# A change to a kernel

A Trainium2 kernel in raw Bass. Each change is traced through the code before it is run; then its result is given, and at the end why.

## The inputs

From the reference program:

~~~python
D_MODEL = 1024
BATCH = 1
SEQ = 512
DEPTH = 1
D_CONV = D_MODEL
CONV_WIDTH = 3
MLA_HEADS = 8
QK_NOPE = 128
QK_ROPE = 64
V_HEAD = 128
Q_LORA = 256
KV_LORA = 128
ROPE_THETA = 10000.0
Q_BLOCK = 128
MEM_LEN = 256
MEM_HEADS = 4
MEM_HEAD_DIM = D_MODEL // MEM_HEADS
N_EXPERTS = 16
EXPERT_FF = 1024
CAPACITY_FACTOR = 2
EPS = 1e-6
IN_COLS = 3 * D_CONV + Q_LORA + KV_LORA + QK_ROPE + 2 * D_MODEL
CHUNK = 64
N_META = 16
POOL_WIDTH = 512
POOL_GROUPS = 4
POOL_GROUP_DIM = POOL_WIDTH // POOL_GROUPS
POOL_WINDOWS = (2, 4, 8, 16)
GLA_HEADS = 4
GLA_DK = 64
GLA_DV = 128
GLA_KEY = GLA_HEADS * GLA_DK
GLA_VAL = GLA_HEADS * GLA_DV
GLA_GATE_RANK = 16
GLA_TAU = 16.0
D_FF = 4 * D_MODEL
IN_SIZES = (POOL_WIDTH, GLA_KEY, GLA_KEY, GLA_VAL, GLA_VAL, GLA_GATE_RANK, D_MODEL, D_MODEL)
N_IN = sum(IN_SIZES)
IN_SPLITS = [int(s) for s in np.cumsum(IN_SIZES)[:-1]]
_drawn_inputs = setup_inputs
def setup_inputs(seed=0):
    out = dict(first_inputs(seed))
    for name, value in second_inputs(seed + 1).items():
        if name != "x":
            out[name + "_2"] = value
    return out
def setup_inputs(seed=0):
    import zlib
    import numpy as np
    out = dict(_drawn_inputs(seed))
    spreads = {}
    factors = {'conv_b': 3.412,
     'q_norm_g': 8.0,
     'kv_norm_g': 8.0,
     'b_gate': 6.712,
     'norm_mem_g': 8.0,
     'norm_memkv_g': 8.0,
     'norm_moe_g': 3.392,
     'b_gate_2': 4.665,
     'gla_norm_2': 4.116}
    for name, (base, spread) in spreads.items():
        noise = np.random.default_rng([zlib.crc32(name.encode()), seed]).standard_normal(out[name].shape)
        drawn = base * np.exp(spread * noise) if base else spread * noise
        out[name] = __import__('jax').numpy.asarray(drawn.astype(out[name].dtype))
    for name, factor in factors.items():
        out[name] = (out[name] * factor).astype(out[name].dtype)
    return out
~~~

## The kernel

This version passes the check below. Parts that the changes do not touch are left out, as marked.

~~~python
from contextlib import ExitStack
import concourse.bass as bass
from concourse import mybir
import numpy as np
F32 = mybir.dt.float32
F32R = mybir.dt.float32r
I32 = mybir.dt.int32
ALU = mybir.AluOpType
ACT = mybir.ActivationFunctionType
AX_X = mybir.AxisListType.X
P = 128
D = 1024
KT = D // P
S = 512
TT = S // P
# ... lines 16 to 21 left out
QKH = NOPE + ROPE
PAIRS = HEADS // 2
# ... lines 24 to 30 stand in the diff
META = 16
CHUNK = 64
LK = 64
# ... lines 34 to 41 left out
_at = 0
for _name, _n in VEC_SIZES:
# ... lines 44 to 54 left out
_at = 0
for _name, _n in STREAM:
    U0[_name] = _at
# ... lines 58 to 64 stand in the diff
def cuts(g):
    return [(0, 1), (1, 2)] if g in HALVES else [(0, 2)]
# ... lines 67 to 74 left out
X_BASE = {"mem": 0, "moe": KT, "fin1": KT + KT * EPAIRS}
X_BASE["mix2"] = X_BASE["fin1"] + KT
# ... lines 77 to 88 stand in the diff
for _name in (["v0", "v1", "vm0", "v2", "v3", "vm1"]
              + [f"a{i}" for i in range(8)] + [f"r{i}" for i in range(4)]
              + [f"ga{i}" for i in range(8)] + [f"gb{i}" for i in range(8)]):
    Z[_name] = len(Z) + 1
OGN = {_name: _i + 1 for _i, _name in enumerate(
# ... lines 94 to 106 left out
class Marks:
    def __init__(self, sem):
        self.sem, self.count, self.at = sem, 0, {}
        self.tile, self.banks = None, {}
    def mark(self, ins, label):
        ins.then_inc(self.sem, 1)
        self.banks[label] = self.tile
        self.count += 1
        self.at[label] = self.count
def build(nc, t, out):
    with ExitStack() as ctx:
# ... lines 118 to 120 left out
        def place(name, shape, dtype, offset):
            return nc.alloc_sbuf_tensor_at(name, shape, dtype, offset=offset)
        at = [base]
        def fixed(name, shape, dtype=F32):
# ... lines 125 to 135 left out
        ones = fixed("ones", [P, P])
# ... lines 137 to 141 left out
        sq = fixed("sq", [P, 4, S])
# ... lines 143 to 159 left out
        R = at[0]
        assert R + 124 * 1024 <= base + size, (R, base + size)
        K = 1024
# ... lines 163 to 217 left out
        ew_c = place("ew_c", [P, 4, 8 * UC], F32, R)
# ... lines 219 to 226 stand in the diff
        HN = place("HN", [P, 3, S], F32, R + 108 * K)
        r_fin1 = place("r_fin1", [P, S], F32, R + 114 * K)
        sq_fin1 = place("sq_fin1", [P, 4, S], F32, R + 116 * K)
        HF = place("HF", [P, KT, S], F32, R + 64 * K)
        XG = place("XG", [P, KT, P], F32, R + 96 * K)
        AT = place("AT", [P, KT, P], F32, R + 100 * K)
# ... lines 233 to 241 stand in the diff
        m8 = place("m8", [EXPERTS, 8], F32, R + 107 * K + 288)
        affr = place("affr", [P, TT, EPAIRS, 3], F32, R + 107 * K + 320)
        SG = place("SG", [P, D], F32, t_at)
# ... lines 245 to 257 left out
        def second(name, shape, dtype=F32):
# ... lines 259 to 267 left out
        v2 = second("v2", [P, TT, 512])
# ... lines 269 to 291 left out
        ST = [place("ST0", [P, 8, P], F32, t_at), place("ST1", [P, 8, P], F32, std_at)]
# ... lines 293 to 301 left out
        bank = [ctx.enter_context(nc.psum_tensor(f"bank{i}", [P, S], F32)) for i in range(8)]
        def sem(name):
            return ctx.enter_context(nc.semaphore(name))
# ... lines 305 to 314 left out
        pe_done = sem("pe_done")
        act_step = sem("act_step")
        dve_step = sem("dve_step")
        sq_ready = sem("sq_ready")
        acc_ready = sem("acc_ready")
        std_ready = sem("std_ready")
        hn_ready = sem("hn_ready")
# ... lines 322 to 355 left out
        m_hi_ready = sem("m_hi_ready")
# ... lines 357 to 363 stand in the diff
        mem_lo_ready = sem("mem_lo_ready")
# ... lines 365 to 372 left out
        mpt_1 = sem("mpt_1")
# ... lines 374 to 380 stand in the diff
        aff_ready = sem("aff_ready")
# ... lines 382 to 384 left out
        oh_ready = sem("oh_ready")
        affr_ready = sem("affr_ready")
        xt_ready = sem("xt_ready")
# ... lines 388 to 392 left out
        xg_ready = sem("xg_ready")
# ... lines 394 to 420 left out
        st_ready = sem("st_ready")
        og_sq_ready = sem("og_sq_ready")
        og_std_ready = sem("og_std_ready")
        og_n_ready = sem("og_n_ready")
# ... lines 425 to 438 left out
        chunk_hi_ready = sem("chunk_hi_ready")
        chunk_lo_ready = sem("chunk_lo_ready")
        edges_set = sem("edges_set")
        marks = Marks(pe_done)
        def memsq(k):
            return sq[:, k // 2, (k % 2) * MEM:(k % 2 + 1) * MEM]
# ... lines 445 to 498 left out
        def gate_banks(p):
# ... lines 500 to 505 stand in the diff
            tt, c = 2 * (n % 2), S + 256 * (n // 2 - 2)
# ... lines 507 to 519 left out
        def _(pe):
# ... lines 521 to 523 left out
            def tile(free):
                b = n_tile[0] % NB
                n_tile[0] += 1
                if pending[b] is not None:
                    pe.wait_ge(*pending[b])
                pending[b] = free
                marks.tile = bank[b]
                return bank[b]
# ... lines 532 to 543 left out
            def dense_tiles(u, name, m0, n, rhs, free, kt=8, ready=None, first=0, count=2):
# ... lines 545 to 553 left out
                marks.at[("unit", u)] = marks.at[(name, m0 + count - 1)]
            def norm_sums(name, o=bank[4]):
# ... lines 556 to 570 stand in the diff
            pe.wait_ge(consts_in, 16 * N_CONST)
            pe.wait_ge(meta_act_ready, 1)
            for k in range(KT):
                ins = pe.matmul(bank[5][:, 0:META], ones[:, :], meta_sq[:, k, :], start=(k == 0), stop=(k == KT - 1))
# ... lines 575 to 765 left out
                dense_tiles(U0["glog"] + i, "glog", 2 * i, S, H, lambda m: (gate_ready, m + 1))
# ... lines 767 to 774 stand in the diff
            M = [MM_hi, MM_lo]
            for i in range(4):
                dense_tiles(U0["memkv"] + i, "mk", 2 * i, MEM, M, lambda m: (mkv_ready, m + 1),
# ... lines 778 to 829 left out
            mem_turn(2)
# ... lines 831 to 859 stand in the diff
                    mark(ins, ("tk", at + j))
            n = NORMS.index("moe")
            def token_sums(j):
                for tt in range(TT):
                    ins = pe.matmul(bank[4][:, tt:tt + 1], sq[:, j, tt * P:(tt + 1) * P], ones[:, 0:1],
                                    start=(j == 0 and tt == 0), stop=(j == 1 and tt == TT - 1))
                return ins
# ... lines 867 to 873 stand in the diff
                o = tile((x_ready, 8 + 6 + i + 1))
                for k in range(KT):
# ... lines 876 to 895 stand in the diff
            token_major(6, 2, 6)
            idle(bank[7], 4)
            pe.wait_ge(aff_ready, 1)
            marks.tile = bank[6]
# ... lines 900 to 909 stand in the diff
            for tt in range(TT):
# ... lines 911 to 917 stand in the diff
                      start=True, stop=False)
            for s in range(1, TT):
# ... lines 920 to 926 stand in the diff
                if p >= 2:
                    pe.wait_ge(x_ready, 8 * (p - 2) + 16 + KT)
                for tt in range(TT):
                    ins = pe.matmul(bank[6][:, 0:3], OH[:, tt, :].bitcast(F32), affr[:, tt, p, :],
# ... lines 931 to 936 left out
            def gather(p, cs):
                for c in cs:
                    half, tt = divmod(c, TT)
                    if c == 0:
# ... lines 941 to 965 stand in the diff
                mark(ins, ("xg", p, half))
# ... lines 967 to 991 left out
            def scatter(p, ms):
                for m in ms:
# ... lines 994 to 1000 left out
                    for part in (YO_hi, YO_lo):
                        ins = pe.matmul(o[:, :], part[:, m * P:(m + 1) * P], OT[:, p % 2, :],
                                        start=(part is YO_hi), stop=(part is YO_lo))
# ... lines 1004 to 1017 stand in the diff
                        slot_turn(p)
# ... lines 1019 to 1089 left out
            for half in range(2):
# ... lines 1091 to 1096 left out
                if half == 0:
                    pe.wait_ge(x_ready, x0 + 5)
                    pe.wait_ge(acc_ready, ACC_AT["mix2"] + 6)
# ... lines 1100 to 1146 left out
            pe.wait_ge(std_ready, NORMS.index("fin1") + 1)
# ... lines 1148 to 1152 left out
            def level(l):
# ... lines 1154 to 1156 left out
                for j in range(4):
# ... lines 1158 to 1161 left out
                    for i in range(4):
                        cp, hp = 2 * (j // 2) + i // 2, i % 2
# ... lines 1164 to 1191 left out
            def update(c):
                o = tile((st_ready, 4 * (c + 1) + 4))
                r = slice(0, META) if c < 0 else slice((c % 2) * CHUNK, (c % 2 + 1) * CHUNK)
                for hp in range(2):
                    kk = KDM[r, hp * P:(hp + 1) * P] if c < 0 else KDT[r, c // 2, hp * P:(hp + 1) * P]
                    vv = VMT[r, hp * 256:(hp + 1) * 256] if c < 0 else v2[r, c // 2, hp * 256:(hp + 1) * 256]
# ... lines 1198 to 1218 stand in the diff
                for h in hs:
# ... lines 1220 to 1225 left out
            def head_roots(hs):
                for h in hs:
                    pe.wait_ge(og_n_ready, OGN[f"r{h}"])
                    if h == 3:
                        pe.wait_ge(og_n_ready, OGN["n0"])
# ... lines 1231 to 1318 left out
            def unit_one(g, u):
# ... lines 1320 to 1328 left out
                if s == 1:
                    pe.wait_ge(std_ready, NORMS.index("ffn") + 1)
# ... lines 1331 to 1366 left out
            def final_sums(half):
                pe.wait_ge(std_ready, n + half)
                for j in range(2):
                    if j:
                        pe.wait_ge(sq_ready, 8 * n + KT * half + KT)
                    else:
                        pe.wait_ge(acc_ready, ACC_AT["fin2"] + 6 * half + 6)
# ... lines 1374 to 1405 left out
        def done(eng, label):
            eng.wait_ge(pe_done, marks.at[label])
            return marks.banks.get(label)
        @block.scalar
        def _(act):
# ... lines 1411 to 1461 left out
            for m, src in enumerate([cqn[:, 0, :], cqn[:, 1, :], ckvn[:, :]]):
                act.activation(sq[:, m, :], src, ACT.Square).then_inc(lat_sq_ready, 1)
# ... lines 1464 to 1556 left out
            for k in range(KT):
                act.activation(memsq(k), memx[:, k, :], ACT.Square).then_inc(mem_sq_ready, 1)
# ... lines 1559 to 1626 left out
            def token_major(ns):
# ... lines 1628 to 1635 stand in the diff
            token_major((4, 5))
            squares("moe", (7,))
            done(act, ("ss", NORMS.index("moe"), KT - 1))
# ... lines 1639 to 1642 left out
            def chunk(p, c):
# ... lines 1644 to 1650 left out
                act.activation(chunk_hi[c % 3][:, :], TK[:, tt, half * S:(half + 1) * S], ACT.Copy).then_inc(chunk_hi_ready, 1)
            def gathered(p):
                done(act, ("at", p - 1, 1))
                for c in range(2 * TT):
                    if c == 6:
                        done(act, ("gather", p, 3))
                        act.activation(SG[:, 0:S], bank[4][:, :], ACT.Copy).then_inc(xt_ready, 1)
                    chunk(p, c)
                done(act, ("gather", p, 7))
                act.activation(SG[:, S:2 * S], bank[5][:, :], ACT.Copy).then_inc(xt_ready, 1)
            def featured(p):
                for half in range(2):
# ... lines 1663 to 1672 stand in the diff
                for half in range(2):
                    act.activation(SG[:, half * S:(half + 1) * S], gate_banks(p)[half][:, :], ACT.Silu,
# ... lines 1675 to 1702 left out
            for m in range(KT):
                act.wait_ge(x_ready, X_BASE["fin1"] + m + 1)
                act.activation(U_hi[:, m, META:TOK], X[:, m, :], ACT.Copy, scale=g12[:, m:m + 1]).then_inc(u_hi_ready, 1)
                act.activation(sqw[:, m, :], X[:, m, :], ACT.Square, scale=wq[:, m:m + 1]).then_inc(sq_ready, 1)
# ... lines 1707 to 1713 left out
            def normalised(ms):
                for m in ms:
                    act.wait_ge(hn_ready, 24 + m + 1)
# ... lines 1717 to 1777 left out
            act.activation(de[:, :, :], B2[:, :, META + CHUNK - 1:TOK:CHUNK], ACT.Exp).then_inc(qe_exp, 1)
# ... lines 1779 to 1791 left out
            def head_his(hs):
                for h in hs:
                    act.wait_ge(og_n_ready, OGN[f"n{h}"])
# ... lines 1795 to 1827 left out
            for i in range(4):
# ... lines 1829 to 1834 left out
                for j, m in enumerate((2 * i + 1, 2 * i)):
                    act.wait_ge(hn_ready, n + j + 1)
                    act.activation(C_hi[:, m, :], T[:, m % 2, :], ACT.Copy).then_inc(h_hi_ready, 1)
                act.wait_ge(hn_ready, n + 3)
# ... lines 1839 to 1891 left out
            for half in range(2):
                c = token_half(half)
                for m in range(KT):
                    if m >= 4:
                        act.wait_ge(acc_ready, ACC_AT["fin2"] + 6 * half + m - 3)
                    act.wait_ge(x_ready, X_BASE["fin2"] + KT * half + m + 1)
                    act.activation(sq[:, (m - 1) % 3 + 1 if m else 0, c], X[:, m, c], ACT.Square).then_inc(sq_ready, 1)
# ... lines 1899 to 1902 left out
        def _(dve):
            steps = [0]
            def link(ins):
                steps[0] += 1
                ins.then_inc(dve_step, 1)
                dve.wait_ge(dve_step, steps[0])
            def rest(dst, src, hi_part):
                return dve.tensor_tensor(out=dst, in0=src, in1=hi_part.bitcast(F32), op=ALU.subtract)
# ... lines 1911 to 1919 stand in the diff
                    s = sq_of(name)
                    dve.tensor_tensor(out=s[:, 0, :], in0=s[:, 0, :], in1=s[:, (m - 1) % 3 + 1, :],
                                      op=ALU.add).then_inc(acc_ready, 1)
# ... lines 1923 to 1929 left out
            def h_lo(name, m):
                k = SPLIT_NORMS.index(name)
                dve.wait_ge(h_hi_ready, 8 * k + m + 1)
                rest(H_lo[:, m, :], T[:, m % 2, :], H_hi[:, m, :]).then_inc(h_lo_ready, 1)
# ... lines 1934 to 1941 left out
            dve.memset(ones[:, :], 1.0).then_inc(ones_set, 1)
# ... lines 1943 to 1978 left out
            rest(meta_lo[:, :, :], meta[:, :, :], meta_hi[:, :, :]).then_inc(meta_dve_ready, 1)
            dve.wait_ge(edges_set, 1)
            split_lo(U0["lat"] + 3)
            for i in range(4):
# ... lines 1983 to 1990 left out
                for m in (2 * i, 2 * i + 1):
# ... lines 1992 to 2002 left out
                    dve.scalar_tensor_tensor(out=y, in0=v[:, 2:S + 2], scalar=vec("conv_w", 16 + m), in1=y,
                                             op0=ALU.mult, op1=ALU.add).then_inc(conv_y_ready, 1)
# ... lines 2005 to 2011 left out
                for m in (2 * i, 2 * i + 1):
                    dve.wait_ge(c_hi_ready, m + 1)
                    rest(C_lo[:, m, :], T[:, m % 2, :], C_hi[:, m, :]).then_inc(c_lo_ready, 1)
# ... lines 2015 to 2020 left out
            def rope(src, dst, o, s, hi, lo):
# ... lines 2022 to 2025 left out
                rest(lo, dst, hi).then_inc(s, 1)
# ... lines 2027 to 2031 left out
            rest(cqn_lo[:, :, :], cqn[:, :, :], cqn_hi[:, :, :]).then_inc(lat_ready, 1)
            def query_weight(t):
                dve.wait_ge(stage_in, 80 * t + 80)
                link(dve.tensor_copy(uq_hi[:, :, :], uq_w[:, :, :]))
                rest(uq_lo[:, :, :], uq_w[:, :, :], uq_hi[:, :, :]).then_inc(lat_ready, 1)
            query_weight(0)
            def queries(t, h):
                dve.wait_ge(qk_hi_ready, 4 * t + 2 * h + 1)
                rest(qn_lo[:, h, :], marks.banks[("q", t, h)][:, :], qn_hi[:, h, :]).then_inc(qk_lo_ready, 1)
            def keys(t, h):
                dve.wait_ge(qk_hi_ready, 4 * t + 2 * h + 2)
                rest(kn_lo[:, h, :], marks.banks[("k", t, h)][:, :], kn_hi[:, h, :]).then_inc(qk_lo_ready, 1)
# ... lines 2044 to 2110 left out
                gated(2 * t + 1)
# ... lines 2112 to 2126 stand in the diff
                    link(dve.tensor_tensor(out=G2[:, m, :], in0=o[:, :], in1=G2[:, m, :], op=ALU.mult))
                    dve.tensor_tensor(out=G1[:, m, :], in0=G1[:, m, :], in1=G2[:, m, :], op=ALU.add)\
                       .then_inc(m_ready, 1)
                for m in (2 * i, 2 * i + 1):
                    dve.wait_ge(m_hi_ready, m + 1)
                    rest(H_lo[:, m, :], G1[:, m, :], H_hi[:, m, :]).then_inc(m_lo_ready, 1)
# ... lines 2133 to 2135 left out
            for k in range(KT):
                dve.scalar_tensor_tensor(out=memx[:, k, :], in0=memx[:, k, :], scalar=vec("norm_memkv_g", k),
                                         in1=rstd[:, 0:MEM], op0=ALU.mult, op1=ALU.mult).then_inc(mem_n_ready, 1)
            for i in range(4):
                for k in (2 * i, 2 * i + 1):
                    dve.wait_ge(mem_hi_ready, k + 1)
                    rest(MM_lo[:, k, :], memx[:, k, :], MM_hi[:, k, :]).then_inc(mem_lo_ready, 1)
                for m in (2 * i, 2 * i + 1):
                    o = done(dve, ("mix_out", m))
                    dve.tensor_tensor(out=X[:, m, :], in0=o[:, :], in1=X[:, m, :], op=ALU.add).then_inc(x_ready, 1)
# ... lines 2146 to 2148 left out
            for i in range(8):
                split_lo(U0["memkv"] + i + 2)
                for j in range(2):
# ... lines 2152 to 2157 left out
                    rest(lo, o[:, 0:UC], hi).then_inc(mkv_ready, 1)
# ... lines 2159 to 2162 left out
            for i in range(4):
                for m in (2 * i, 2 * i + 1):
                    dve.wait_ge(mq_hi_ready, m + 1)
                    rest(mq_lo[:, m, :], marks.banks[("mq", m)][:, :], mq_hi[:, m, :]).then_inc(mq_ready, 1)
# ... lines 2167 to 2180 left out
            def mem_turned(h):
                for j in range(2):
                    dve.wait_ge(mpt_0, 2 * h + j + 1)
                    rest(mpt_lo[:, h % 2, j, :], marks.banks[("mpt", h, j)][:, :], mpt_hi[:, h % 2, j, :]).then_inc(mpt_1, 1)
            def mem_valued(h):
                for i in range(2):
                    dve.wait_ge(mo_hi_ready, 2 * h + i + 1)
                    o = marks.banks[("mpv", h, i)]
                    rest(H_lo[:, 2 * h + i, :], o[:, :], H_hi[:, 2 * h + i, :]).then_inc(mo_lo_ready, 1)
# ... lines 2190 to 2199 left out
            mem_valued(2)
# ... lines 2201 to 2214 stand in the diff
                    dve.tensor_scalar(HF[:, m, :], X[:, m, :], vec("norm_moe_g", m), None, ALU.mult).then_inc(hn_ready, 1)
                    if 2 <= m < 7:
                        accumulate("moe", (m - 1,))
# ... lines 2218 to 2220 left out
            dve.wait_ge(std_ready, NORMS.index("moe") + 1)
# ... lines 2222 to 2231 left out
            link(dve.reciprocal(ri[:, 0:TT], sm[:, 0:TT]))
# ... lines 2233 to 2239 stand in the diff
               .then_inc(affr_ready, 1)
            left = done(dve, "aff_t")[0:EXPERTS, :]
# ... lines 2242 to 2253 left out
            dve.tensor_tensor(out=pos[:, :, 0:EXPERTS], in0=o[:, 0:TT * EXPERTS].rearrange("p (a b) -> p a b", a=TT),
                              in1=picked[:, :, :], op=ALU.mult).then_inc(pos_ready, 1)
# ... lines 2256 to 2262 stand in the diff
                                  op=ALU.is_equal).then_inc(oh_ready, 1)
# ... lines 2264 to 2271 left out
            def residual(p):
                for m in range(KT):
                    o = done(dve, ("scatter", p, m))
                    dve.tensor_tensor(out=X[:, m, :], in0=o[:, :], in1=X[:, m, :], op=ALU.add).then_inc(x_ready, 1)
# ... lines 2276 to 2282 stand in the diff
            routed(0)
            for p in range(EPAIRS):
# ... lines 2285 to 2297 left out
                else:
# ... lines 2299 to 2301 left out
                    dve.tensor_scalar(wq, wq, EPS, 1.0 / D, ALU.add, ALU.mult).then_inc(wq_ready, 1)
# ... lines 2303 to 2309 left out
            def weighted(m):
                dve.wait_ge(sq_ready, 8 * NORMS.index("mix2") + m + 1)
                if m >= 4:
                    dve.wait_ge(acc_ready, ACC_AT["mix2"] + m - 3)
                dve.tensor_tensor(out=sqw[:, m % 2, :], in0=sqw[:, m % 2, :], in1=sqw[:, m, :], op=ALU.add).then_inc(acc_ready, 1)
# ... lines 2315 to 2319 left out
            for m in range(KT):
                o = done(dve, ("scatter", EPAIRS - 1, m))
                dve.tensor_tensor(out=X[:, m, :], in0=o[:, :], in1=X[:, m, :], op=ALU.add).then_inc(x_ready, 1)
# ... lines 2323 to 2332 left out
            dve.wait_ge(std_ready, NORMS.index("mix2") + 1)
# ... lines 2334 to 2348 left out
            def normalised(m):
                if m >= 3:
                    dve.wait_ge(h_lo_ready, 16 + m - 2)
                dve.scalar_tensor_tensor(out=HN[:, m % 3, :], in0=X[:, m, :], scalar=g12[:, m:m + 1],
                                         in1=s_tok[:, META:TOK], op0=ALU.mult, op1=ALU.mult).then_inc(hn_ready, 1)
            def normalised_lo(m):
                dve.wait_ge(h_hi_ready, 16 + m + 1)
                rest(H2_lo[:, m, META:TOK], HN[:, m % 3, :], H2_hi[:, m, META:TOK]).then_inc(h_lo_ready, 1)
# ... lines 2357 to 2373 left out
            for i in range(2):
                o = done(dve, ("z", i))
                dve.tensor_scalar(ZB[:, i, META:TOK], o[:, :], vec("b_gate_2", i), None, ALU.add).then_inc(zb_ready, 1)
# ... lines 2377 to 2416 left out
                norm_tile("fin1", "norm_final_g", m, X[:, m, :], x_ready)
# ... lines 2418 to 2578 left out
            for i in range(4):
# ... lines 2580 to 2603 left out
                for j, m in enumerate((2 * i + 1, 2 * i)):
                    dve.wait_ge(h_hi_ready, 8 * k + 3 * i + j + 1)
                    rest(C_lo[:, m, :], T[:, m % 2, :], C_hi[:, m, :]).then_inc(h_lo_ready, 1)
                dve.wait_ge(h_hi_ready, 8 * k + 3 * i + 3)
                rest(TR_lo[:, :, i, :], TR_sums[:, :, i, :], TR_hi[:, :, i, :]).then_inc(h_lo_ready, 1)
# ... lines 2609 to 2632 left out
            def hidden_lo(s):
                for j in range(2):
                    dve.wait_ge(ff_hi_ready, 2 * s + j + 1)
                    f = FF[s // 4 % 2]
                    rest(f[1][:, 2 * (s % 4) + j, :], hidden_of(s)[:, j, :], f[0][:, 2 * (s % 4) + j, :]).then_inc(ff_lo_ready, 1)
# ... lines 2638 to 2644 left out
            def second_out(g, m):
# ... lines 2646 to 2648 left out
                dve.tensor_tensor(out=X[:, m, :], in0=ffo[:, m % 2, :], in1=X[:, m, :], op=ALU.add).then_inc(x_ready, 1)
# ... lines 2650 to 2679 left out
            def final_squares(half, ms):
                c = token_half(half)
                for m in ms:
                    dve.wait_ge(sq_ready, 8 * NORMS.index("fin2") + KT * half + m + 1)
                    if m > 1:
                        dve.wait_ge(acc_ready, ACC_AT["fin2"] + 6 * half + m - 1)
                    dve.tensor_tensor(out=sq[:, 0, c], in0=sq[:, 0, c], in1=sq[:, (m - 1) % 3 + 1, c],
                                      op=ALU.add).then_inc(acc_ready, 1)
            def final_rstd(half):
                dve.wait_ge(std_ready, NORMS.index("fin2") + half + 1)
# ... lines 2690 to 2720 left out
        def _(sp):
# ... lines 2722 to 2736 left out
            first = dense(raw[:, 0, :])
# ... lines 2738 to 2777 left out
            sp.dma_start(memx[:, :, :], t["memT"].rearrange("(k p) s -> p k s", p=P)).then_inc(mem_in, 16)
# ... lines 2779 to 2785 stand in the diff
            matrix("memq", t["w_mem_q"], 4)
# ... lines 2787 to 2789 left out
            def expert_load(g, a, b):
                p, w, q, e = g // EUNITS, g % EUNITS // 4, g % 4 // 2, g % 2
                dst = expert_slot(g, a, b).rearrange("p q n -> p (q n)")
                src = experts[w][2 * p + e, q][:, a * 8 * UC:b * 8 * UC]
                if g >= ESLOTS:
                    o = g - ESLOTS
                    done(sp, ("mu", o // EUNITS, o % EUNITS // 4, 2 * (o % 4 // 2) + b - 1))
                sp.dma_start(dst, src).then_inc(ew_in[LANDED[(g, a)][0]], 16)
# ... lines 2798 to 2804 stand in the diff
            done(sp, ("mem_out", KT - 1))
            for g in (4, 5, 6, 7):
# ... lines 2807 to 2814 stand in the diff
                elif HALVES.index(g) % 2 == 0:
                    for a in range(2):
                        for e in range(2):
                            expert_load(g + e, a, a + 1)
# ... lines 2819 to 2824 left out
            sp.wait_ge(x_ready, X_BASE["fin1"] + KT)
# ... lines 2826 to 2859 left out
def constants():
    c = {"ident": np.eye(P, dtype=np.float32)}
    c["slot_ids"] = np.tile(np.arange(1, CAP + 1, dtype=np.float32), (P, 1))
    half = ROPE // 2
    rot = np.zeros((P, P), np.float32)
    for b in range(0, P, ROPE):
        for i in range(half):
            rot[b + half + i, b + i] = -1.0
# ... lines 2868 to 2874 stand in the diff
    reset = np.ones(TOK, np.float32)
    reset[0] = 0.0
    reset[META::CHUNK] = 0.0
# ... lines 2878 to 2887 left out
_WEIGHTS = ["w_in", "w_conv_out", "w_uq", "w_ukv", "w_mla_out", "w_mix_out", "w_mem_q", "w_mem_kv", "w_mem_out",
            "w_exp_gate", "w_exp_up", "w_exp_down", "w_in_2", "w_pool_mix_2", "w_pool_out_2", "w_gate_up_2",
            "w_gla_out_2", "w_out_2", "w_ff1_2", "w_ff2_2"]
def kernel(**inputs):
# ... lines 2892 to 2895 left out
    x = {k: _np.asarray(v) for k, v in inputs.items()}
    arrays = {n: _np.ascontiguousarray(x[n]) for n in _WEIGHTS}
    arrays["xT"] = _np.ascontiguousarray(x["x"][0].T)
# ... lines 2899 to 2906 stand in the diff
    arrays["vecs"] = _np.ascontiguousarray(_np.concatenate(cols, axis=1))
    arrays.update(constants())
# ... lines 2909 to 2917 left out
~~~

## The check

Each version is built for the chip and then run in the instruction-level simulator with its race detector on. The run must end, and the outputs must be finite and agree with the reference within bounds. A version can fail by a data race, a semaphore race, a deadlock, NaN or inf, wrong values, a read of memory that it has not written, or a refusal by the build. The simulator fills memory that was never written with NaN and refuses most reads of bytes that still belong to an earlier tile.

## Change 1, to the kernel above

~~~diff
--- before.py
+++ after.py
@@ -24,7 +24,6 @@
 MEM = 256
 MHEADS = 4
 EXPERTS = 16
-RCOLS = 32
 CAP = 2 * S // EXPERTS
 EPAIRS = EXPERTS // 2
 CONV_COLS = 3 * D
@@ -58,7 +57,7 @@
     _at += _n
 EUNITS = 12
 MEM_NORM_AT = {2: (0, 1), 3: (2,), 4: (3, 4), 5: (5,), 6: (6, 7)}
-BUSY = 48
+BUSY = 13
 ESLOTS = 10
 SCRATCH = 32
 HALVES = (10, 11, 12, 13, 92, 93, 94, 95)
@@ -77,12 +76,7 @@
 X_BASE["ffn"] = X_BASE["mix2"] + KT
 X_BASE["fin2"] = X_BASE["ffn"] + KT * NFF
 NORMS = ["mix1", "mem", "moe", "mix2", "fin1", "ffn", "fin2"]
-WHOLE = ("mem", "fin1")
-ACC_AT = {}
-_at = 0
-for _name in NORMS:
-    ACC_AT[_name] = _at
-    _at += 7 if _name in WHOLE else 6
+ACC_AT = {n: 6 * i for i, n in enumerate(NORMS)}
 SPLIT_NORMS = ["mix1", "mem", "mix2", "ffn"]
 HN_NORMS = ["mix1", "mem", "moe", "mix2", "ffn"]
 Z = {}
@@ -219,8 +213,6 @@
         ew_d = place("ew_d", [P, 2, 8 * UC], F32, R + 64 * K)
         TK = place("TK", [P, TT, D], F32, R + 32 * K)
         ew_g = place("ew_g", [P, 2, 8 * UC], F32, R + 48 * K)
-        T0_hi = place("T0_hi", [P, TT, S], F32R, R + 48 * K)
-        T0_lo = place("T0_lo", [P, TT, S], F32R, R + 56 * K)
         U_hi = place("U_hi", [P, KT, TOK], F32R, R + 33 * K)
         U_lo = place("U_lo", [P, KT, TOK], F32R, R + 33 * K + KT * TOK * 4)
         sqw = place("sqw", [P, KT, S], F32, R + 108 * K)
@@ -233,9 +225,7 @@
         aff_t = place("aff_t", [EXPERTS, S], F32, R + 100 * K)
         picked = place("picked", [P, TT, EXPERTS], F32, R + 102 * K)
         OH = place("OH", [P, TT, P], F32R, R + 104 * K)
-        w_router = place("w_router", [P, KT, RCOLS], F32, R + 104 * K)
-        stacked = place("stacked", [P, EXPERTS], F32, R + 105 * K)
-        LG = place("LG", [P, S], F32, R + 102 * K)
+        w_router = place("w_router", [P, KT, EXPERTS], F32, R + 106 * K)
         slot_ids = place("slot_ids", [P, CAP], F32, R + 106 * K + 512)
         aff = place("aff", [P, TT, EXPERTS], F32, R + 106 * K + 768)
         pos = place("pos", [P, TT, EXPERTS + 2], F32, R + 107 * K)
@@ -357,7 +347,6 @@
         m_lo_ready = sem("m_lo_ready")
         mem_in = sem("mem_in")
         mem_sq_ready = sem("mem_sq_ready")
-        mem_acc_ready = sem("mem_acc_ready")
         mem_std_ready = sem("mem_std_ready")
         mem_n_ready = sem("mem_n_ready")
         mem_hi_ready = sem("mem_hi_ready")
@@ -374,7 +363,6 @@
         mo_hi_ready = sem("mo_hi_ready")
         mo_lo_ready = sem("mo_lo_ready")
         router_in = sem("router_in")
-        lg_ready = sem("lg_ready")
         tk_ready = sem("tk_ready")
         logit_ready = sem("logit_ready")
         logit_exp = sem("logit_exp")
@@ -500,6 +488,8 @@
             return bank[0:2] if p % 2 == 0 else bank[2:4]
         def up_banks(p):
             return bank[2:4] if p % 2 == 0 else bank[0:2]
+        def first_bank(q):
+            return (bank[4], bank[5], bank[2], bank[3])[q]
         def tk_part(h, n):
             if n < 4:
                 return h[:, n, 0:S]
@@ -556,15 +546,11 @@
                 n = NORMS.index(name)
                 if n:
                     pe.wait_ge(std_ready, n)
+                pe.wait_ge(acc_ready, ACC_AT[NORMS[n]] + 6)
                 s = sq_of(name)
-                if name in WHOLE:
-                    pe.wait_ge(acc_ready, ACC_AT[name] + 7)
-                    mark(pe.matmul(o[:, :], ones[:, :], s[:, 0, :], start=True, stop=True), ("ss", n, KT - 1))
-                else:
-                    pe.wait_ge(acc_ready, ACC_AT[name] + 6)
-                    pe.matmul(o[:, :], ones[:, :], s[:, 0, :], start=True, stop=False)
-                    pe.wait_ge(sq_ready, 8 * n + KT)
-                    mark(pe.matmul(o[:, :], ones[:, :], s[:, 1, :], start=False, stop=True), ("ss", n, KT - 1))
+                pe.matmul(o[:, :], ones[:, :], s[:, 0, :], start=True, stop=False)
+                pe.wait_ge(sq_ready, 8 * n + KT)
+                mark(pe.matmul(o[:, :], ones[:, :], s[:, 1, :], start=False, stop=True), ("ss", n, KT - 1))
                 marks.banks[("ss", n, KT - 1)] = o
             H = [H_hi, H_lo]
             pe.wait_ge(ones_set, 1)
@@ -767,8 +753,10 @@
             for i in range(4):
                 dense_tiles(U0["mla_out"] + i, "mla_out", 2 * i, S, [C_hi, C_lo], lambda m: (m_ready, m + 1))
                 if i == 1:
-                    pe.wait_ge(mem_acc_ready, 3)
-                    mark(pe.matmul(bank[5][:, 0:MEM], ones[:, :], memsq(0), start=True, stop=True), "mem_ss")
+                    for k in range(KT):
+                        pe.wait_ge(mem_sq_ready, k + 1)
+                        ins = pe.matmul(bank[5][:, 0:MEM], ones[:, :], memsq(k), start=(k == 0), stop=(k == KT - 1))
+                    mark(ins, "mem_ss")
             for i in range(4):
                 dense_tiles(U0["mix_out"] + i, "mix_out", 2 * i, S, H, lambda m: (x_ready, m + 1),
                             ready=(m_lo_ready, 0))
@@ -831,29 +819,18 @@
             mem_turn(3)
             mem_values(2)
             mem_values(3)
-            pe.wait_ge(router_in, 64)
-            def part_logits(ks):
-                pe.wait_ge(hn_ready, 16 + ks[-1] + 1)
+            pe.wait_ge(router_in, 48)
+            def logits(ks):
                 for k in ks:
-                    r = slice(RCOLS * (k % 4), RCOLS * (k % 4 + 1))
-                    ins = pe.matmul(bank[6][r, :], w_router[:, k, :], HF[:, k, :], start=(k < 4), stop=(k >= 3))
-                return ins
-            def summed_logits():
-                pe.wait_ge(lg_ready, 1)
-                for tt in range(TT):
-                    pe.matmul(bank[5][:, tt * EXPERTS:(tt + 1) * EXPERTS], LG[:, tt * P:(tt + 1) * P], stacked[:, :],
-                              start=(tt == 0), stop=False)
-            def last_logits():
-                k = KT - 1
-                pe.wait_ge(hn_ready, 16 + k + 1)
-                for tt in range(TT):
-                    ins = pe.matmul(bank[5][:, tt * EXPERTS:(tt + 1) * EXPERTS], HF[:, k, tt * P:(tt + 1) * P],
-                                    w_router[:, k, 0:EXPERTS], start=False, stop=(tt == TT - 1))
+                    pe.wait_ge(hn_ready, 16 + k + 1)
+                    for tt in range(TT):
+                        ins = pe.matmul(bank[5][:, tt * EXPERTS:(tt + 1) * EXPERTS], HF[:, k, tt * P:(tt + 1) * P],
+                                        w_router[:, k, :], start=(k == 0 and tt == 0), stop=(k == KT - 1 and tt == TT - 1))
                 return ins
             def token_major(k0, n, at):
                 per = 4 // n
                 for j in range(TT // per):
-                    o = tile((tk_ready if at + j >= 4 else chunk_lo_ready, at + j + 1))
+                    o = tile((tk_ready, at + j + 1))
                     for i in range(4):
                         tt = per * j + i // n
                         ins = pe.transpose(o[:, i * P:(i + 1) * P], HF[:, k0 + i % n, tt * P:(tt + 1) * P], ident[:, :])
@@ -867,7 +844,8 @@
             for i in range(3):
                 dense_tiles(U0["mem_out"] + i, "mem_out", 2 * i, S, H, lambda m: (x_ready, 8 + m + 1),
                             ready=(mo_lo_ready, 0))
-            part_logits(range(4))
+                if i:
+                    logits((2 * i - 2, 2 * i - 1))
             token_major(0, 4, 0)
             w = unit(U0["mem_out"] + 3)
             for i in range(2):
@@ -876,20 +854,19 @@
                     ins = mm3(o[:, :], [x[:, k, i * P:(i + 1) * P] for x in w], [x[:, k, :] for x in H], k == 0, k == KT - 1)
                 mark(ins, ("mem_out", 6 + i))
                 if i == 0:
+                    logits((4, 5))
                     token_major(4, 2, 4)
-                    marks.tile = bank[6]
-                    mark(part_logits(range(4, KT - 1)), "part_logits")
+                    logits((6,))
                     pe.wait_ge(std_ready, n)
-                    pe.wait_ge(acc_ready, ACC_AT["moe"] + 6)
+                    pe.wait_ge(acc_ready, ACC_AT[NORMS[n]] + 6)
                     token_sums(0)
             marks.at[("unit", U0["mem_out"] + 3)] = marks.at[("mem_out", 7)]
             def idle(o, n):
                 for _ in range(n):
                     pe.matmul(o[:, 0:P], ident[:, :], ident[:, :], start=True, stop=True)
             idle(bank[7], 6)
-            summed_logits()
             marks.tile = bank[5]
-            mark(last_logits(), "logits")
+            mark(logits((7,)), "logits")
             pe.wait_ge(sq_ready, 8 * n + KT)
             marks.tile = bank[4]
             mark(token_sums(1), ("ss", n, KT - 1))
@@ -900,10 +877,10 @@
             for tt in range(TT):
                 ins = pe.transpose(bank[6][0:EXPERTS, tt * P:(tt + 1) * P], aff[:, tt, :], ident[:, :])
             mark(ins, "aff_t")
-            pe.wait_ge(chunk_hi_ready, 4)
+            pe.wait_ge(tk_ready, 4)
             def busy(n):
                 for i in range(n):
-                    pe.matmul(bank[5][:, :], T0_hi[:, i % TT, 0:P], T0_hi[:, i % TT, :], start=True, stop=True)
+                    pe.matmul(bank[5][:, :], TK[:, i % TT, 0:P], TK[:, i % TT, 0:S], start=True, stop=True)
             busy(BUSY)
             pe.wait_ge(left_ready, 1)
             marks.tile = bank[7]
@@ -911,7 +888,7 @@
                 ins = pe.transpose(bank[7][:, tt * EXPERTS:(tt + 1) * EXPERTS], aff_t[:, tt * P:(tt + 1) * P],
                                    ident[0:EXPERTS, 0:EXPERTS])
             mark(ins, "left")
-            busy(2)
+            busy(1)
             pe.wait_ge(picked_ready, 1)
             marks.tile = bank[6]
             pe.matmul(bank[6][:, 0:TT * EXPERTS], tri[:, :], picked[:, :, :].rearrange("p a b -> p (a b)"),
@@ -920,7 +897,7 @@
                 ins = pe.matmul(bank[6][:, s * EXPERTS:TT * EXPERTS], ones[:, :],
                                 picked[:, 0:TT - s, :].rearrange("p a b -> p (a b)"), start=False, stop=(s == TT - 1))
             mark(ins, "pos")
-            busy(4)
+            busy(1)
             flush()
             def scales(p):
                 pe.wait_ge(affr_ready, 1)
@@ -941,25 +918,21 @@
                         pe.wait_ge(oh_ready, p + 1)
                     if p >= 2 and tt == 0:
                         pe.wait_ge(x_ready, 8 * (p - 2) + 16 + 4 + half + 1)
-                    pe.wait_ge(chunk_lo_ready, 4 + 8 * (p - 1) + c + 1)
+                    pe.wait_ge(chunk_lo_ready, 8 * (p - 1) + c + 1)
                     for part in (chunk_hi, chunk_lo):
                         ins = pe.matmul(bank[4 + half][:, :], OH[:, tt, :], part[c % 3][:, :],
                                         start=(tt == 0 and part is chunk_hi), stop=(tt == TT - 1 and part is chunk_lo))
                     mark(ins, ("gather", p, c))
-            def first_gather():
-                pe.wait_ge(oh_ready, 1)
-                pe.wait_ge(chunk_lo_ready, 4)
-                for tt in range(TT):
-                    for part in (T0_hi, T0_lo):
-                        ins = pe.matmul(bank[4][:, :], OH[:, tt, :], part[:, tt, :],
-                                        start=(tt == 0 and part is T0_hi), stop=(tt == TT - 1 and part is T0_lo))
-                mark(ins, ("first", 0))
-                for tt in range(TT):
-                    ins = pe.matmul(bank[5][:, :], OH[:, tt, :].bitcast(F32), TK[:, tt, S:2 * S],
-                                    start=(tt == 0), stop=(tt == TT - 1))
-                mark(ins, ("first", 1))
+            def first_gather(q):
+                o = marks.tile = first_bank(q)
+                for j in range(2):
+                    half, i = divmod(2 * q + j, 4)
+                    for tt in range(TT):
+                        ins = pe.matmul(o[:, j * P:(j + 1) * P], TK[:, tt, half * S + i:(half + 1) * S:4],
+                                        OH[:, tt, :].bitcast(F32), start=(tt == 0), stop=(tt == TT - 1))
+                mark(ins, ("first", q))
             def feature_turn(p, half):
-                pe.wait_ge(xt_ready, 2 * p + half + 1)
+                pe.wait_ge(xt_ready, 2 * (p - 1) + half + 1)
                 for i in range(4):
                     ins = pe.transpose(bank[4 + half][:, i * P:(i + 1) * P],
                                        SG[:, half * S + i:(half + 1) * S:4], ident[:, :])
@@ -1004,14 +977,14 @@
                     mark(ins, ("scatter", p, m))
             pe.wait_ge(tk_ready, 8)
             pe.wait_ge(pos_ready, 1)
-            first_gather()
-            for half in range(2):
-                feature_turn(0, half)
+            pe.wait_ge(oh_ready, 1)
             for p in range(EPAIRS):
                 if p:
                     pe.wait_ge(at_ready, 2 * p)
                 for q in range(4):
-                    pe.wait_ge(xg_ready, 2 * p + q // 2 + 1)
+                    if p == 0:
+                        first_gather(q)
+                    pe.wait_ge(xg_ready, 4 + 2 * (p - 1) + q // 2 + 1 if p else q + 1)
                     expert_step(p, 0, q, XG, gate_banks(p))
                     if p == 0 and q == 1:
                         scales(p)
@@ -1198,21 +1171,17 @@
                     ins = pe.matmul(o[:, hp * 256:(hp + 1) * 256], kk, vv, start=True, stop=True)
                 mark(ins, ("u", c))
             def heads(hs):
-                o = {}
                 for h in hs:
-                    o[h] = tile((og_n_ready, OGN[f"s{h}"]))
+                    r = slice((h % 2) * LK, (h % 2 + 1) * LK)
+                    o = tile((og_n_ready, OGN[f"s{h}"]))
                     for cp in range(TT):
-                        pe.matmul(o[h][:, cp * P:(cp + 1) * P], v2[:, cp, h * P:(h + 1) * P],
+                        pe.matmul(o[:, cp * P:(cp + 1) * P], v2[:, cp, h * P:(h + 1) * P],
                                   S2[:, h % 2, 2 * cp + h // 2, :], start=(cp == 0), stop=False)
-                pe.wait_ge(st_ready, 32)
-                for c in range(8):
-                    for h in hs:
-                        r = slice((h % 2) * LK, (h % 2 + 1) * LK)
-                        ins = pe.matmul(o[h][:, c * CHUNK:(c + 1) * CHUNK], ST[h // 2][r, c, :],
+                    pe.wait_ge(st_ready, 32)
+                    for c in range(8):
+                        ins = pe.matmul(o[:, c * CHUNK:(c + 1) * CHUNK], ST[h // 2][r, c, :],
                                         QE[r, h // 2, c * CHUNK:(c + 1) * CHUNK], start=False, stop=(c == 7))
-                        if c == 7:
-                            marks.tile = o[h]
-                            mark(ins, ("o", h))
+                    mark(ins, ("o", h))
             def head_sums(hs):
                 if hs[0]:
                     pe.wait_ge(og_std_ready, hs[0])
@@ -1628,8 +1597,6 @@
                 for n in ns:
                     o = done(act, ("tk", n))
                     act.activation(tk_part(TK, n), tk_view(o, n), ACT.Copy).then_inc(tk_ready, 1)
-                    if n < 4:
-                        act.activation(T0_hi[:, n, :], o[:, :], ACT.Copy).then_inc(chunk_hi_ready, 1)
             squares("moe", range(6))
             token_major(range(4))
             squares("moe", (6,))
@@ -1663,10 +1630,10 @@
                     done(act, ("xg", p, half))
                     act.activation(XG[:, 4 * half:4 * half + 4, :],
                                    bank[4 + half][:, :].rearrange("p (a b) -> p a b", a=4), ACT.Copy).then_inc(xg_ready, 1)
-            for half in range(2):
-                done(act, ("first", half))
-                act.activation(SG[:, half * S:(half + 1) * S], bank[4 + half][:, :], ACT.Copy).then_inc(xt_ready, 1)
-            featured(0)
+            for q in range(4):
+                done(act, ("first", q))
+                act.activation(XG[:, 2 * q:2 * q + 2, :], first_bank(q)[:, 0:2 * P].rearrange("p (a b) -> p a b", a=2),
+                               ACT.Copy).then_inc(xg_ready, 1)
             for p in range(EPAIRS):
                 act.wait_ge(gs_ready, 3 * p + 3)
                 done(act, ("mu", p, 0, 3))
@@ -1911,9 +1878,9 @@
             def split_lo(u):
                 dve.wait_ge(w_hi_ready, u + 1)
                 rest(w_slot(u, False), raw[:, u % RAW, :], w_slot(u, True)).then_inc(w_lo_ready, 1)
-            def accumulate(name, ms=None):
+            def accumulate(name, ms=range(1, KT - 1)):
                 n = NORMS.index(name)
-                for m in ms or range(1, KT if name in WHOLE else KT - 1):
+                for m in ms:
                     dve.wait_ge(sq_ready, 8 * n + m + 1)
                     if m > 1:
                         dve.wait_ge(acc_ready, ACC_AT[name] + m - 1)
@@ -2112,15 +2079,7 @@
             split_lo(U0["glog"] + 5)
             for i in range(4, 8):
                 split_lo(U0["glog"] + i + 2)
-            def memory_sums():
-                dve.wait_ge(mem_sq_ready, KT)
-                link(dve.tensor_tensor(out=sq[:, 0:2, :], in0=sq[:, 0:2, :], in1=sq[:, 2:4, :], op=ALU.add))
-                dve.tensor_tensor(out=sq[:, 0, :], in0=sq[:, 0, :], in1=sq[:, 1, :], op=ALU.add).then_inc(mem_acc_ready, 2)
-                dve.wait_ge(mem_acc_ready, 2)
-                dve.tensor_tensor(out=memsq(0), in0=memsq(0), in1=memsq(1), op=ALU.add).then_inc(mem_acc_ready, 1)
             for i in range(4):
-                if i == 1:
-                    memory_sums()
                 for m in (2 * i, 2 * i + 1):
                     o = done(dve, ("mla_out", m))
                     dve.wait_ge(gate_ready, KT + m + 1)
@@ -2201,14 +2160,8 @@
             mem_valued(3)
             for i in range(4):
                 for m in (2 * i, 2 * i + 1):
-                    if m == 6:
-                        for n in range(4):
-                            dve.wait_ge(chunk_hi_ready, n + 1)
-                            rest(T0_lo[:, n, :], marks.banks[("tk", n)][:, :], T0_hi[:, n, :]).then_inc(chunk_lo_ready, 1)
                     if m == 7:
                         accumulate("moe", (6,))
-                        o = done(dve, "part_logits")
-                        dve.tensor_copy(LG[:, :], o[:, :]).then_inc(lg_ready, 1)
                     o = done(dve, ("mem_out", m))
                     dve.tensor_tensor(out=X[:, m, :], in0=o[:, :], in1=X[:, m, :], op=ALU.add).then_inc(x_ready, 1)
                     dve.wait_ge(x_ready, KT + m + 1)
@@ -2233,7 +2186,7 @@
             dve.tensor_tensor(out=aff[:, :, :], in0=aff[:, :, :],
                               in1=ri[:, 0:TT].unsqueeze(2).broadcast_to([P, TT, EXPERTS]), op=ALU.mult)\
                .then_inc(aff_ready, 1)
-            dve.wait_ge(router_in, 64)
+            dve.wait_ge(router_in, 48)
             dve.wait_ge(aff_ready, 1)
             link(dve.tensor_copy(affr[:, :, :, 0:2], aff[:, :, :].rearrange("p t (a b) -> p t a b", b=2)))
             dve.tensor_copy(affr[:, :, :, 2:3], rstd_t[:, :].unsqueeze(2).unsqueeze(3).broadcast_to([P, TT, EPAIRS, 1]))\
@@ -2256,7 +2209,7 @@
             dve.wait_ge(pos_ready, 1)
             def one_hot(p):
                 if p:
-                    done(dve, ("ot", p - 1))
+                    done(dve, ("ot", p - 1) if p > 1 else ("first", 3))
                 dve.tensor_tensor(out=OH[:, :, :].rearrange("p t (e s) -> p t e s", e=2),
                                   in0=slot_ids[:, :].unsqueeze(1).unsqueeze(1).broadcast_to([P, TT, 2, CAP]),
                                   in1=pos[:, :, 2 * p:2 * p + 2].unsqueeze(3).broadcast_to([P, TT, 2, CAP]),
@@ -2276,7 +2229,7 @@
             def chunks(p):
                 for c in range(2 * TT):
                     half, tt = divmod(c, TT)
-                    dve.wait_ge(chunk_hi_ready, 4 + 8 * (p - 1) + c + 1)
+                    dve.wait_ge(chunk_hi_ready, 8 * (p - 1) + c + 1)
                     rest(chunk_lo[c % 3][:, :], TK[:, tt, half * S:(half + 1) * S], chunk_hi[c % 3][:, :])\
                         .then_inc(chunk_lo_ready, 1)
             one_hot(0)
@@ -2779,7 +2732,6 @@
             sp.dma_start(w_router[:, :, :], t["w_router"]).then_inc(router_in, 16)
             sp.dma_start(slot_ids[:, :], t["slot_ids"]).then_inc(router_in, 16)
             sp.dma_start(tri[:, :], t["tri"]).then_inc(router_in, 16)
-            sp.dma_start(stacked[:, :], t["stacked"]).then_inc(router_in, 16)
             matrix("mla_out", t["w_mla_out"], 4)
             matrix("mix_out", t["w_mix_out"], 4)
             matrix("memkv", t["w_mem_kv"], 8)
@@ -2798,7 +2750,7 @@
             done(sp, ("mla_out", KT - 1))
             expert_load(1, 0, 2)
             done(sp, ("mpv", 3, 1))
-            for g in (2, 3):
+            for g in (2, 3, 9):
                 expert_load(g, 0, 2)
             sp.wait_ge(w_lo_ready, U0["zk"])
             expert_load(0, 0, 2)
@@ -2807,8 +2759,6 @@
                 expert_load(g, 0, 2)
             done(sp, ("tk", 7))
             expert_load(8, 0, 2)
-            done(sp, ("first", 0))
-            expert_load(9, 0, 2)
             for g in range(ESLOTS, EPAIRS * EUNITS):
                 if g not in HALVES:
                     expert_load(g, 0, 2)
@@ -2868,7 +2818,6 @@
             rot[b + i, b + half + i] = 1.0
     c["rot"] = rot
     c["tri"] = np.triu(np.ones((P, P), np.float32))
-    c["stacked"] = np.tile(np.eye(RCOLS, dtype=np.float32)[:, 0:EXPERTS], (P // RCOLS, 1))
     inv = (1.0 / (np.float32(10000.0) ** (np.arange(0, ROPE, 2, dtype=np.float32) / np.float32(ROPE)))).astype(np.float32)
     ang = np.arange(S, dtype=np.float32)[None, :] * np.tile(inv, P // half)[:, None]
     c["cos"], c["sin"] = np.cos(ang).astype(np.float32), np.sin(ang).astype(np.float32)
@@ -2899,8 +2848,7 @@
     arrays["memT"] = _np.ascontiguousarray(x["mem"][0].T)
     arrays["meta"] = _np.ascontiguousarray(x["meta_tokens_2"].T.reshape(KT, P, META).transpose(1, 0, 2))
     arrays["keys_2"] = _np.ascontiguousarray(x["w_in_2"][0][:, 768:768 + UC].reshape(KT, P, UC).transpose(1, 0, 2))
-    arrays["w_router"] = _np.zeros((P, KT, RCOLS), _np.float32)
-    arrays["w_router"][:, :, 0:EXPERTS] = x["w_router"][0].reshape(KT, P, EXPERTS).transpose(1, 0, 2)
+    arrays["w_router"] = _np.ascontiguousarray(x["w_router"][0].reshape(KT, P, EXPERTS).transpose(1, 0, 2))
     cols = [x[n].reshape(k, P).T for n, k in VEC_SIZES]
     cols += [_np.full((P, 1), EPS, _np.float32), _np.ones((P, 1), _np.float32),
              _np.full((P, 1), EPS * EPS, _np.float32)]
~~~

### Trace

1. The diff, hunk by hunk.
- Constants: `RCOLS` goes; `BUSY` 48 to 13; `ACC_AT` becomes 6 per norm, with no `WHOLE`.
- SBUF: `T0_hi`, `T0_lo`, `stacked`, `LG` go; `w_router` moves to R+106K with 16 columns.
- Semaphores: `mem_acc_ready`, `lg_ready` go; `router_in` totals 48; chunk counts lose an offset of 4; `xt_ready` and `xg_ready` are renumbered.
- PE: `norm_sums`, `mem_ss`, router logits (bank 5), `busy`, `first_gather(q)` (banks 4, 5, 2, 3) and `heads`.
- ACT: no `T0_hi` copies; `XG` is filled straight from PSUM.
- DVE: `accumulate` default, `memory_sums` removed, T0 remainders and `LG` copy removed, `one_hot(1)` waits on `("first", 3)`.
- SP: no `stacked` load; `expert_load(9)` moves up to follow `("mpv", 3, 1)`.
- Host: `w_router` is unpadded.

2. Norm counts. Do "mem" and "fin1" still meet their waits? The default `range(1, KT - 1)` gives m = 1..6, six increments. `ACC_AT` is 0, 6, 12, 18, 24, 30, 36. For "mem" PE waits for 12. The last square, m = 7, lies in slot (7-1)%3+1 = 1, and PE adds slot 1 after `sq_ready` 8n+8. "moe" issues `accumulate` with m-1 = 1..5 and then `(6,)`: six, total 18. The printed "fin2" lines use 6 per half. The call for "fin1" is left out; through the default it gives six. The sums close.

3. `mem_ss`. PE now reads `memsq(0..7)`, each after `mem_sq_ready` k+1, into bank 5 with start at k=0 and stop at k=7. ACT writes the eight squares. Can PE wait for ever? In the old code DVE waited for all eight before `("mla_out", 2)`, so the squares did not need later outputs. Can "mem" squares overwrite `sq` early? They need X, which DVE updates after the `memx` scaling; that scaling uses the `rstd` derived from `mem_ss`. The ordering line between is left out, but the dependence is unchanged in kind. No failure shows.

4. Router layout. `w_router` is 8*16*4 = 512 B at R+106K, ending where `slot_ids` starts (R+106K+512). `slot_ids` ends at +768, `aff` at 107K, `pos` at 107K+288, `m8` at +320. `OH` is 2 KiB from 104K, ending at 106K. No overlap among these. The three router DMAs give 48, which PE and DVE await. The host array reshapes to [128, 8, 16], matching the tile. Who held R+106K before the DMA is left out.

5. Logits. PE order: `(0,1)` at i=1, `(2,3)` at i=2, then `(4,5)`, `(6,)`, `(7,)`. Each k waits for `hn_ready` 16+k+1, written by DVE with `HF[:, k]`. `token_major(0,4,0)` has no wait of its own; k=3 was already awaited. The same holds for 4, 5 and for 6, 7. Bank 5 is one group: start at k=0, tt=0 clears the bits, and tt=1..3 overwrite their own columns; the Trainium skill's PSUM page says a write without the first flag overwrites where the bit is clear and adds where set. Does another start hit bank 5 meanwhile? `token_sums` uses bank 4, `idle` bank 7; ordinary tiles use banks below `NB`, which is left out. The mark "logits" gets bank 5.
Deadlock? DVE at m=7 waits for square 6, which ACT makes after tk 0..3; PE issues those before mem_out 6 and 7, needing HF 0..3. Tiles are freed by `tk_ready`. It closes.

6. `busy` reads `TK[:, i % TT, 0:S]` after `tk_ready` 4. ACT's first four copies fill exactly `h[:, n, 0:S]` for n=0..3. Bank 5's logits were consumed before `aff_ready`, which PE awaited. Closed.

7. `first_gather`. Output is TK-transposed times OH: stationary 128 columns at step 4, moving 128 slots, both F32. For q=0: half 0, i = 0, 1; q=1: i = 2, 3; q=3: half 1, i = 2, 3. ACT stores `XG[:, 2*q:2*q+2]`, which is index 4*half+i, as `feature_turn` gives for p>=1 from step-4 `SG`. The j=1 start clears bits after j=0 is complete; data stays. Reads follow `tk_ready` 8, `oh_ready` 1.
Banks: 4 held token sums, consumed before `pos_ready`; 2 and 3 held tiles released by `flush()`. `up_banks(0)` is 2:4; does an up step write them early? `expert_step(0,0,3)` waits for `xg_ready` 4, so all four copies have ended.

8. Counts for p>=1. `xg_ready`: 4+2(p-1)+q//2+1; p=1 gives 5, 5, 6, 6, and ACT adds 2 per p. `xt_ready`: only `gathered(p>=1)` increments, so 2(p-1)+half+1 is 1, 2 for p=1 and 13, 14 for p=7. Chunks: PE and DVE both use 8(p-1)+c+1; ACT and DVE no longer add four at first. The reuse lines inside ACT's `chunk` are left out.

9. `one_hot(1)`. Could OH be overwritten before `slot_turn(0)` reads it? The line after `scales(p)`, at the same indentation, is `slot_turn(p)`, so both run at p=0, q=1, ahead of `first_gather(2)` and `(3)`. The TensorE page states that matmuls start and complete in program order, so `("first", 3)` covers them, and it is now the last reader; waiting on `("ot", 0)` would have been too early. For p>1 the old wait stands. ACT's copies need no DVE step, so no cycle forms.

10. `SG`. Formerly ACT copied into it first; now the Silu is its first write after T at the same bytes. T's readers ended in the "mem" split, which PE consumed long before. Closed.

11. Expert 9. A slot is q by 8*UC; `ew_g` at R+48K..64K is one slot, formerly T0's. T0 was filled from tk 0 on, with `mem_out` 6 and 7 still reading H, so H is not there. The load now starts after `("mpv", 3, 1)`. With PE's in-order completion, attention operands are dead by then. T0 no longer exists to clash. `TK` ends at 48K, `HF` begins at 64K. The expert slot map, earlier occupants and `LANDED` are left out; unit 0 already loads after units 1..3, so load order there was never numeric.

12. `heads`. Per head: tile, four full products, `st_ready` 32, eight state products, mark. `marks.tile` is set by `tile`. Within one call of `heads` each head has its own bank and one start. Repeating a satisfied wait is harmless.

13. Weighing. No printed line leads to a fault. The riskiest new access is the early load of expert 9, closed as far as printed by `done(sp, ("mpv", 3, 1))`; next is `one_hot(1)`, closed by `slot_turn(p)` at q=1. Left-out parts that remain are the old tenants of R+48K and R+106K. The forecast is a pass; a data race on the early load would be the first alternative.

Verdict before the run: it passes the check (chance of passing: 83 in 100).

### Result

The version passed the check. It also gave the right result on a Trainium2 chip.

## Why change 1 passed

A near version failed with a data race:

~~~text
RaceCondition: Single-core race (core 0)
WRITE(OH_136) without proper synchronization with prior op READ(OH_136) which is PE instruction #3318, but this WRITE is only synchronized with PE instructions through #3313.
Prior Instruction I-4023 :  PE Matmult out=[dt.float32@bank2_set+128:[[512, 128], [1, 128]]] in=[dt.float32@OH_136_set:[[512, 128], [1, 128]], dt.float32@TK_123_set+513:[[4096, 128], [4, 128]]] start_tensor_calc=True stop_tensor_calc=False tile_size=(128, 128) tile_position=(0, 0) 
[cut]
~~~

From that version to this one:

~~~diff
--- before.py
+++ after.py
@@ -2210,5 +2210,5 @@
             def one_hot(p):
                 if p:
-                    done(dve, ("ot", p - 1))
+                    done(dve, ("ot", p - 1) if p > 1 else ("first", 3))
                 dve.tensor_tensor(out=OH[:, :, :].rearrange("p t (e s) -> p t e s", e=2),
                                   in0=slot_ids[:, :].unsqueeze(1).unsqueeze(1).broadcast_to([P, TT, 2, CAP]),
~~~

The easiest break was the rewrite of `OH` for pair 1. `first_gather()` used to run whole before the pair loop, so all its reads of `OH` were issued ahead of `slot_turn(0)`, and `("ot", 0)` covered them. Now `first_gather(q)` runs inside the loop, while `slot_turn(p)` still sits under `if p == 0 and q == 1:`. So `first_gather(2)` and `first_gather(3)` read `OH` after that turn.

The near version kept `done(dve, ("ot", p - 1))`. Its message names the pair: the write of `OH_136` against PE #3318, ordered only through #3313. The read has `OH` as one operand, `bank2_set+128` as output and `TK_123_set+513` at step 4. That is `first_gather(2)` with j = 1, tt = 0: half 1, i = 1, 512 + 1 = 513. The line marking `("ot", 0)` is left out; #3313 likely belongs to that turn.

`("first", 3)` is marked on the last product of `first_gather(3)`. The TensorE page says matmuls complete in program order, so waiting for it covers every pair-0 read. That page and the code decide the case; the message confirms it. The near version was not run on a chip.

The trace in hindsight. Step 9 decided it: it placed `slot_turn(0)` ahead of the last two gathers and said that waiting on `("ot", 0)` "would have been too early", which the near version's message confirms. Step 13 put the expert 9 load first and `one_hot(1)` second; the run showed the fault of the second. Steps 4, 10 and 11 rested partly on left-out lines (earlier tenants of the bytes, the slot map), step 5 on the unseen `NB` and step 7 on the unseen body of `flush()`. The simulator's pass finds no race there in this build, and the right result on the chip agrees; neither shows the unseen lines.

To carry over. When a change moves reads of a buffer to after the instruction whose mark releases that buffer, find the new last reader and check that the next write waits on it, for each trip where the order differs.
